# A change to a kernel

A Trainium2 kernel in Tile. Each change is traced through the code before it is run; then its result is given, and at the end why.

## The inputs

From the reference program:

~~~python
D_MODEL = 1024
BATCH = 1
SEQ = 2048
DEPTH = 1
GRID_W = 64
CTX_LEN = 256
D_MIX = D_MODEL
EPS = 1e-6
A_GROUPS = 4
A_WIDTH = D_MIX // 2
A_GROUP_DIM = A_WIDTH // A_GROUPS
CHUNK_A = 128
ROWS_PER_CHUNK = CHUNK_A // GRID_W
B_HEADS = 4
B_WIDTH = D_MIX - A_WIDTH
B_DV = B_WIDTH // B_HEADS
B_DK = B_DV // 2
B_KEY_WIDTH = B_HEADS * B_DK
GATE_RANK = 16
GATE_TAU = 16.0
CHUNK_B = 64
N_GROUPS = 8
EXPERTS_PER_GROUP = 8
N_EXPERTS = N_GROUPS * EXPERTS_PER_GROUP
TOP_K = 2
D_EXPERT = D_MODEL // 2
MOE_BLOCK = 128
OFF_AU = 0
OFF_AV = OFF_AU + A_WIDTH
OFF_BQ = OFF_AV + A_WIDTH
OFF_BR = OFF_BQ + B_KEY_WIDTH
OFF_BK = OFF_BR + B_WIDTH
OFF_BV = OFF_BK + B_KEY_WIDTH
OFF_BG = OFF_BV + B_WIDTH
D_IN = OFF_BG + 2 * GATE_RANK
kernel_name = 'hymba_gmlp_gla_hmoe_dit'
_drawn_inputs = setup_inputs
def setup_inputs(seed: int = 0) -> dict:
    key = jax.random.key(seed)
    ks = jax.random.split(key, 32)
    L, D = DEPTH, D_MODEL
    nrm = lambda k, shape, s: jax.random.normal(k, shape, jnp.float32) * s
    return {
        'x': nrm(ks[0], (BATCH, SEQ, D), 1.0),
        'c': nrm(ks[1], (BATCH, D), 1.0),
        'ctx': nrm(ks[2], (BATCH, CTX_LEN, D), 1.0),
        'c_ctx': nrm(ks[3], (D,), 1.0),
        'w_mod': nrm(ks[4], (L, D, 6 * D), 0.5 * D ** -0.5),
        'b_mod': nrm(ks[5], (L, 6 * D), 0.01),
        'g_norm1': 1.0 + nrm(ks[6], (L, D), 0.01),
        'w_in': nrm(ks[7], (L, D, D_IN), D ** -0.5),
        'ln_v_g': 1.0 + nrm(ks[8], (L, A_WIDTH), 0.01),
        'ln_v_b': nrm(ks[9], (L, A_WIDTH), 0.01),
        'w_sp': nrm(ks[10], (L, A_GROUPS, CHUNK_A, CHUNK_A), CHUNK_A ** -0.5),
        'b_sp': 1.0 + nrm(ks[11], (L, A_GROUPS, CHUNK_A), 0.01),
        'w_gate_up': nrm(ks[12], (L, 2, GATE_RANK, B_KEY_WIDTH), GATE_RANK ** -0.5),
        'b_gate': nrm(ks[13], (L, 2, B_KEY_WIDTH), 0.01),
        'g_gla': 1.0 + nrm(ks[14], (L, B_WIDTH), 0.01),
        'w_out': nrm(ks[15], (L, D_MIX, D), D_MIX ** -0.5),
        'g_norm2': 1.0 + nrm(ks[16], (L, D), 0.01),
        'w_router_g': nrm(ks[17], (L, D, N_GROUPS), D ** -0.5),
        'b_router_g': nrm(ks[18], (L, N_GROUPS), 0.01),
        'w_router_e': nrm(ks[19], (L, D, N_EXPERTS), D ** -0.5),
        'b_router_e': nrm(ks[20], (L, N_EXPERTS), 0.01),
        'w1': nrm(ks[21], (L, N_EXPERTS, D, D_EXPERT), D ** -0.5),
        'w3': nrm(ks[22], (L, N_EXPERTS, D, D_EXPERT), D ** -0.5),
        'w2': nrm(ks[23], (L, N_EXPERTS, D_EXPERT, D), D_EXPERT ** -0.5),
        'g_final': 1.0 + nrm(ks[24], (D,), 0.01),
    }
def setup_inputs(seed=0):
    import zlib
    import numpy as np
    out = dict(_drawn_inputs(seed))
    spreads = {}
    factors = {'ctx': 6.405,
     'c_ctx': 8.0,
     'b_mod': 4.192,
     'g_norm1': 8.0,
     'ln_v_g': 8.0,
     'ln_v_b': 8.0,
     'b_sp': 8.0,
     'b_gate': 8.0,
     'g_gla': 8.0,
     'g_norm2': 8.0,
     'b_router_g': 8.0,
     'b_router_e': 25.258,
     'g_final': 31.505}
    for name, (base, spread) in spreads.items():
        noise = np.random.default_rng([zlib.crc32(name.encode()), seed]).standard_normal(out[name].shape)
        drawn = base * np.exp(spread * noise) if base else spread * noise
        out[name] = __import__('jax').numpy.asarray(drawn.astype(out[name].dtype))
    for name, factor in factors.items():
        out[name] = (out[name] * factor).astype(out[name].dtype)
    return out
~~~

## The kernel

This version passes the check below. Parts that the changes do not touch are left out, as marked.

~~~python
from contextlib import ExitStack
import concourse.bass as bass
import concourse.tile as tile
from concourse import mybir
from concourse._compat import with_exitstack
F32 = mybir.dt.float32
F32R = mybir.dt.float32r
BF = mybir.dt.bfloat16
I32 = mybir.dt.int32
U32 = mybir.dt.uint32
AF = mybir.ActivationFunctionType
OP = mybir.AluOpType
AX = mybir.AxisListType
P = 128
S, D, LC = 2048, 1024, 256
KD = D // P
NT, NCT = S // P, LC // P
NP, NCP = NT // 2, NCT // 2
H, DK, DV, CB = 4, 64, 128, 64
G, NE, EG, F = 8, 64, 8, 512
KF = F // P
EPS = 1e-6
RS_C = 2.0 ** -65.56
@with_exitstack
def kernel_body(ctx: ExitStack, tc: tile.TileContext, a: dict, out: bass.AP):
# ... lines 26 to 28 left out
    const = ctx.enter_context(tc.tile_pool(name="const", bufs=1))
    dram = ctx.enter_context(tc.tile_pool(name="dram", bufs=1, space=bass.MemoryType.DRAM))
    ps1 = ExitStack()
    psp = ps1.enter_context(tc.tile_pool(name="ps", bufs=1, space=bass.MemoryType.PSUM))
    wa = ctx.enter_context(tc.tile_pool(name="wa", bufs=14))
    wb = ctx.enter_context(tc.tile_pool(name="wb", bufs=16))
    p1s = ExitStack()
    p1k = p1s.enter_context(tc.tile_pool(name="p1k", bufs=1))
    p1x = p1s.enter_context(tc.tile_pool(name="p1x", bufs=4))
    NB = {"tp": 2, "mm": 4, "aux": 2}
    def pt(tag, shape, name):
        return psp.tile(list(shape), F32, name=name, tag=tag, bufs=NB[tag])
    def dt(name, shape):
        return dram.tile(list(shape), F32, name=name)
# ... lines 43 to 51 left out
    def rsqrt(sm, dst, src, scale, n):
        x = sm.tile([P, n], F32, name="rs_x", tag=f"rs_x{n}", bufs=2)
        t = sm.tile([P, n], F32, name="rs_t", tag=f"rs_t{n}", bufs=2)
        vec.tensor_scalar(x, src, scale, EPS, op0=OP.mult, op1=OP.add)
        vec.tensor_scalar(t.bitcast(I32), x.bitcast(I32), 1, 0x7FFFFFFF,
                          op0=OP.logical_shift_right, op1=OP.bitwise_xor)
        vec.tensor_scalar(dst, t, RS_C, None, op0=OP.mult)
        for _ in range(3):
            vec.scalar_tensor_tensor(t, dst, -0.5, dst, op0=OP.mult, op1=OP.mult)
            vec.tensor_tensor(t, t, x, op=OP.mult)
            vec.scalar_tensor_tensor(dst, t, 1.5, dst, op0=OP.add, op1=OP.mult)
    def split_w(raw, hi, lo):
        act.activation(hi, raw, AF.Copy)
        vec.tensor_tensor(lo, raw, hi.bitcast(F32), op=OP.subtract)
    def mm3(o, lh, ll, wh, wl, start, stop):
        pe.matmul(o, lh, wh, start=start, stop=False)
        pe.matmul(o, lh, wl, start=False, stop=False)
        pe.matmul(o, ll, wh, start=False, stop=stop)
    def wraw(stg, src, n, per, cols, tag="x", bufs=2):
        out_ = []
        for k0 in range(0, n, per):
            m = min(per, n - k0)
            raw = stg.tile([P, m, cols], F32, name="raw", tag=tag, bufs=bufs)
            sp.dma_start(out=raw, in_=src[:, k0:k0 + m])
            out_.append(raw)
        return out_
    def wsplit1(raw, wp, hs, ls):
        m, cols = raw.shape[1], raw.shape[2]
        hi = wp.tile([P, m, cols], F32R, name="hi", tag="w")
        lo = wp.tile([P, m, cols], F32R, name="lo", tag="w")
        split_w(raw, hi, lo)
        hs += [hi[:, i] for i in range(m)]
        ls += [lo[:, i] for i in range(m)]
    def cload(name, shape, src=None, dt=F32, p=const):
        t = p.tile(list(shape), dt, name=name)
        sp.dma_start(out=t, in_=a[name] if src is None else src)
        return t
    es = ExitStack()
    wk = es.enter_context(tc.tile_pool(name="p1a", bufs=1))
    XT = {}
    def xload(pr):
        isc = pr < 0
        XT[pr] = []
        for t in range(2):
            x = wk.tile([P, D], F32, name="x", tag="x", bufs=2)
            r0 = (2 * (pr + NCP if isc else pr) + t) * P
            sp.dma_start(out=x, in_=(a["ctx"] if isc else a["x"])[r0:r0 + P])
            XT[pr].append(x)
    cs = cload("cs", [P, KD, 2])
# ... lines 101 to 103 left out
    sig = const.tile([P, KD, 2], F32, name="sig")
    act.activation(sig, cs, AF.Silu)
    aT = const.tile([P, KD, 2], F32, name="aT")
    shT = const.tile([P, KD, 2], F32, name="shT")
    mrow = wa.tile([2, 2, 512], F32, name="mrow0", tag="w"), wa.tile([2, 2, 512], F32, name="mrow1", tag="w")
    bmod = wa.tile([2, D], F32, name="bmod0", tag="w"), wa.tile([2, D], F32, name="bmod1", tag="w")
# ... lines 110 to 112 left out
    mtile = [wb.tile([P, D], F32, name="wt", tag="w") for _ in range(2 * KD)]
# ... lines 114 to 118 left out
    wup = p1k.tile([33, H, 2, DK], F32, name="wup")
# ... lines 120 to 125 left out
    dec = p1k.tile([P, 2 * (NT + NCT), H], F32, name="dec")
# ... lines 127 to 129 left out
    zgT = [wk.tile([33, P], F32, name=f"zgT{i}") for i in range(2)]
    for z in zgT:
        vec.memset(z[32:33], 1.0)
    sf = [wk.tile([64, 512], F32, name=f"sf{i}") for i in range(2)]
    vec.memset(sf[0], 0.0)
    tt = wk.tile([P, 4, P], F32, name="tt")
    wsp = wk.tile([P, 4, P], F32, name="wsp")
    lng = wk.tile([P, 4], F32, name="lng")
    nsf = 0
    def xnorm(pr):
        ss = wk.tile([P, 2], F32, name="ss", tag="ss")
        for t in range(2):
            sq = wk.tile([P, D], BF, name="sq", tag="ke")
            act.activation(sq, XT[pr][t], AF.Square, accum_out=ss[:, t:t + 1])
        rs = wk.tile([P, 2], F32, name="rs", tag="rs")
        rsqrt(wk, rs, ss, 1.0 / D, 2)
        for t in range(2):
            vec.tensor_scalar(XT[pr][t], XT[pr][t], rs[:, t:t + 1], None, op0=OP.mult)
    XH, XL = {}, {}
    def xhl_new(pr, g):
        for X, n in ((XH, "xh"), (XL, "xl")):
            if g == 0:
                X[pr] = []
            X[pr].append(p1x.tile([P, 2, 256], F32R, name=n, tag=n))
        return XH[pr][-1], XL[pr][-1]
    def xtr(pr, g):
        isc = pr < 0
# ... lines 157 to 162 left out
        xf = wk.tile([P, 2, 256], F32, name="xf", tag="xf", bufs=2)
        j = 1 if isc else 0
        for i in range(2):
            c = 2 * g + i
# ... lines 167 to 169 left out
        if not isc:
            pool.dma_start(out=xD[pr, :, 2 * g:2 * g + 2], in_=xf)
    KG, PV, KZ, VV, LA, PB, PR, KDt, KE = ({} for _ in range(9))
    def lhs(pr, t, k):
        ts = slice(t * P, (t + 1) * P)
        return XH[pr][k // 2][:, k % 2, ts], XL[pr][k // 2][:, k % 2, ts]
    def kv_mm(pr, t, k0, k1):
        ti = 2 * pr + t
# ... lines 178 to 184 left out
        if k1 == KD:
            KZ[ti] = wk.tile([P, 288], F32, name="kz", tag="kz", bufs=2)
            act.activation(KZ[ti], KG[ti], AF.Copy)
            VV[ti] = wk.tile([P, 512], F32, name="vv", tag="vv", bufs=2)
# ... lines 189 to 191 left out
    def zg_t(ti):
        pz = pt("tp", [32, P], "pz")
        pe.transpose(pz, KZ[ti][:, 256:288], ident)
        vec.tensor_copy(zgT[ti % 2][0:32], pz)
    def lg_mm(ti):
        lg = pt("aux", [P, 512], "lg")
        pe.matmul(lg, zgT[ti % 2], wup_f, start=True, stop=True)
        LA[ti] = wk.tile([P, 512], F32, name="la", tag="la")
        e1 = wk.tile([P, 512], F32, name="e1", tag="e1")
        act.activation(e1, lg, AF.Abs)
        act.activation(e1, e1, AF.Exp, scale=-1.0)
        act.activation(e1, e1, AF.Ln, bias=1.0)
        vec.scalar_tensor_tensor(LA[ti], lg, 0.0, e1, op0=OP.min, op1=OP.subtract)
    def pb_mm(ti):
        isc = ti < 0
        ci = 2 * (ti + NCT)
        la = LA[ti]
        lav = la.rearrange("p (h d k) -> p d h k", h=H, d=2)
        pr_ = pt("aux", [P, 2, H, DK], "pr_")
        pe.matmul(pr_[:, 0], str_f, lav[:, 0], start=True, stop=True)
        pe.matmul(pr_[:, 1], str_b, lav[:, 1], start=True, stop=True)
        if not isc:
            pb = pt("aux", [P, 2, H, DK], "pb")
            pe.matmul(pb[:, 0], tri_f, lav[:, 0], start=True, stop=True)
            pe.matmul(pb[:, 1], tri_b, lav[:, 1], start=True, stop=True)
        pd = pt("tp", [P, H, 2], "pd")
        for h in range(H):
            pe.matmul(pd[:, h], la[:, h * P:(h + 1) * P], chm, start=True, stop=True)
        kk = KZ[ti][:, 0:256].rearrange("p (h k) -> p h k", h=H)
        er = wk.tile([P, 2, H, DK], F32, name="er", tag="er")
        act.activation(er, pr_, AF.Exp)
        KDt[ti] = wk.tile([P, H, 2, DK], F32, name="kd", tag="kd")
        for d in range(2):
            vec.tensor_tensor(KDt[ti][:, :, d], kk, er[:, d], op=OP.mult)
        if not isc:
            en = wk.tile([P, 2, H, DK], F32, name="en", tag="e1")
            act.activation(en, pb, AF.Exp, scale=-1.0)
            KE[ti] = wk.tile([P, H, 2, DK], F32, name="ke", tag="ke")
            for d in range(2):
                vec.tensor_tensor(KE[ti][:, :, d], kk, en[:, d], op=OP.mult)
            eb = wk.tile([P, 512], F32, name="eb", tag="eb")
# ... lines 233 to 235 left out
    def pk_tr(ti):
        pk = pt("aux", [P, 512], "pk")
        for h in range(H):
            pe.transpose(pk[:, h * P:(h + 1) * P], KE[ti][:, h].rearrange("p d k -> p (d k)"), ident)
        kt = wk.tile([P, 512], F32, name="kt", tag="kt")
        vec.tensor_copy(kt, pk)
        pool.dma_start(out=kveD[ti, :, 0:512], in_=kt)
    def pkv_mm(ti):
        nonlocal nsf
        ci = 2 * (ti + NCT)
        for c in range(2):
            cc = slice(64 * c, 64 * c + 64)
            pkv = pt("aux", [P, 512], "pkv")
            for h in range(H):
                hs = slice(h * P, (h + 1) * P)
                pe.matmul(pkv[:, hs], KDt[ti][cc, h].rearrange("p d k -> p (d k)"), VV[ti][cc, hs],
                          start=True, stop=True)
            s0, s1 = sf[nsf % 2], sf[(nsf + 1) % 2]
            nsf += 1
            if ti >= 0:
                pool.dma_start(out=sD[2 * ti + c], in_=s0)
            kb = wk.tile([P, 512], F32, name="kb", tag="kb", bufs=2)
# ... lines 258 to 263 left out
    PU, PAV, GU, GA = {}, {}, {}, {}
    def u_mm(pr, cp, i):
        if i == 0:
            PU[pr, cp] = pt("mm", [P, 2, 256], "pu")
        cs_ = slice((2 * cp + i) * P, (2 * cp + i + 1) * P)
        for k in range(KD):
            mm3(PU[pr, cp][:, i], uh[k][:, cs_], ul[k][:, cs_], XH[pr][k // 2][:, k % 2], XL[pr][k // 2][:, k % 2],
                k == 0, k == KD - 1)
    def u_gelu(pr, cp):
        GU[cp] = wk.tile([P, 2, 256], F32, name="gu", tag="gu", bufs=2)
        act.activation(GU[cp], PU[pr, cp], AF.Gelu_apprx_tanh)
    def av_mm(pr, t, k0, k1):
        if k0 == 0:
            PAV[t] = pt("mm", [P, 512], "pav")
        for k in range(k0, k1):
            lh, ll = lhs(pr, t, k)
            mm3(PAV[t], lh, ll, ah[k], al[k], k == 0, k == KD - 1)
    def av_ln(t):
        ga = GA[t] = wk.tile([P, 4, P], F32, name="ga", tag="ga", bufs=2)
        act.activation(ga, PAV[t], AF.Gelu_apprx_tanh)
        st = wk.tile([P, 4, 6], F32, name="st", tag="st")
        mv = wk.tile([P, 4, 2], F32, name="mv", tag="mv")
# ... lines 286 to 289 left out
        rs = wk.tile([P, 4], F32, name="rs4", tag="rs4")
# ... lines 291 to 293 left out
    def psx_mm(pr, t):
        ti, ga = 2 * pr + t, GA[t]
        ts = slice(t * P, (t + 1) * P)
        psx = pt("aux", [P, 4, P], "psx")
        for g in range(4):
            pe.matmul(psx[:, g], ga[:, g], wsp[:, g], start=True, stop=True)
        mf = wk.tile([P, 4, P], F32, name="mf", tag="mf")
        for g in range(4):
            vec.scalar_tensor_tensor(mf[:, g], psx[:, g], lng[:, g:g + 1], tt[:, g], op0=OP.mult, op1=OP.add)
        for cp in range(2):
            vec.tensor_tensor(mf[:, 2 * cp:2 * cp + 2], mf[:, 2 * cp:2 * cp + 2], GU[cp][:, :, ts], op=OP.mult)
        pool.dma_start(out=mxD[ti, :, 0:4], in_=mf)
# ... lines 306 to 320 left out
    vec.scalar_tensor_tensor(aT, pmt[:, KD:], 1.0, g1T[:, :, None].to_broadcast([P, KD, 2]), op0=OP.add, op1=OP.mult)
    kgs = [lambda i=i: wsplit1(raw_kg[i], wa, kgh, kgl) for i in range(3)]
    vs = [lambda i=i: wsplit1(raw_v[i], wa, vh, vl) for i in range(4)]
    for f in (kgs[0], vs[0], vs[1], kgs[1], vs[2], kgs[2], vs[3]):
        f()
# ... lines 326 to 329 left out
    def ua_load(i):
        src, k = (a["w_u"], i) if i < KD else (a["w_av"], i - KD)
        raw = wk.tile([P, 512], F32, name="raw", tag="gu" if i % 4 < 2 else "ga", bufs=2)
        sp.dma_start(out=raw, in_=src[:, k])
        raw_ua.append(raw)
    def ua_split(i):
        hs, ls = (uh, ul) if i < 4 else (ah, al)
        hi = wb.tile([P, 2, 512], F32R, name="hi", tag="w")
        lo = wb.tile([P, 2, 512], F32R, name="lo", tag="w")
        for j in range(2):
            split_w(raw_ua[2 * i + j], hi[:, j], lo[:, j])
            hs.append(hi[:, j])
            ls.append(lo[:, j])
    lnb = wk.tile([P, 512], F32, name="lnb", tag="eb")
    bsp = wk.tile([1, 512], F32, name="bsp", tag="mf")
# ... lines 345 to 366 left out
    for g in range(4):
        pe.matmul(ptt[:, g], lnb[:, g * P:(g + 1) * P], wsp[:, g], start=True, stop=False)
        pe.matmul(ptt[:, g], ones[0:1], bsp[:, g * P:(g + 1) * P], start=False, stop=True)
    vec.tensor_copy(tt, ptt)
    ua_split(3)
# ... lines 372 to 378 left out
    for pr in range(NP):
# ... lines 380 to 382 left out
        if pr:
            psx_mm(pr - 1, 0)
        else:
            pkv_mm(-1)
        kv_mm(pr, 1, 0, 2)
# ... lines 388 to 394 left out
        if nx:
            xnorm(pr + 1)
        else:
            raw_q = wraw(wk, a["w_q"], KD, 4, 256)
            raw_r = wraw(wk, a["w_r"], KD, 2, 512)
# ... lines 400 to 425 left out
    T = NT - 1
# ... lines 427 to 437 left out
    QP, RP = {}, {}
    def q_mm(ti):
        QP[ti] = pt("mm", [P, 256], "pq")
        for k in range(KD):
            mm3(QP[ti], *lhs(ti // 2, ti % 2, k), qh[k], ql[k], k == 0, k == KD - 1)
    def r_mm(ti, k0, k1):
        if k0 == 0:
            RP[ti] = pt("mm", [P, 512], "prr")
        for k in range(k0, k1):
            mm3(RP[ti], *lhs(ti // 2, ti % 2, k), rh[k], rl[k], k == 0, k == KD - 1)
# ... lines 448 to 453 left out
    for e in range(NE):
        if e + 1 < NE:
            seq += [(e + 1, k) for k in range(KD)]
        seq += [(e, KD + k) for k in range(KF)]
    W, WT = {}, []
    NW, NR = 27, 28
    def wload(n):
        for m in range(len(W), min(n, len(seq))):
            if m < NR:
                WT.append((wa if m < 14 else wb if m < NW else wk).tile([P, D], F32, name=f"we{m}", tag="w" if m < NW else f"we{m}"))
            e, k = seq[m]
            W[e, k] = WT[m % NR]
            sp.dma_start(out=W[e, k], in_=a["w_e"][e, :, k * D:(k + 1) * D])
    es = ExitStack()
    wk = es.enter_context(tc.tile_pool(name="p1c", bufs=1))
    atf = wk.tile([P, H, P], F32, name="atf")
    atb = wk.tile([P, H, P], F32, name="atb")
    pool.memset(atf, 0.0)
    pool.memset(atb, 0.0)
    sc = [wk.tile([P, 512], F32, name=f"sc{i}") for i in range(5)]
    pool.memset(sc[0][64:128], 0.0)
    nsb = 0
    def back(ci):
        nonlocal nsb
        s0, s1 = sc[nsb % 5], sc[(nsb + 1) % 5]
        nsb += 1
        kb = wk.tile([P, 512], F32, name="kbb", tag="kbb", bufs=2)
        sp.dma_start(out=kb[64:128], in_=kvbD[ci])
        for h in range(H):
            hs = slice(h * P, (h + 1) * P)
            pool.tensor_scalar(s1[64:128, hs], s0[64:128, hs], dec[64:128, ci, h:h + 1], None, op0=OP.mult)
        pool.tensor_tensor(s1[64:128], s1[64:128], kb[64:128], op=OP.add)
    KVE, SS, QE, QT, AT, SR, PO, BO, XF = ({} for _ in range(9))
    def c_x(pr):
        XF[pr] = []
        for i in range(2):
            xf = wk.tile([P, 4, 256], F32, name="xfc", tag="x", bufs=2)
            sp.dma_start(out=xf, in_=xD[pr, :, 4 * i:4 * i + 4])
            XF[pr].append(xf)
    def c_split(pr, g):
        split_w(XF[pr][g // 2][:, 2 * (g % 2):2 * (g % 2) + 2], *xhl_new(pr, g))
    def c_kv(ti):
        KVE[ti] = [wk.tile([P, 512], F32, name=f"kve{i}", tag=f"kve{i}", bufs=2) for i in range(3)]
        for i in (2, 0, 1):
            sp.dma_start(out=KVE[ti][i], in_=kveD[ti, :, i * 512:(i + 1) * 512])
    def c_st(ti):
        SS[ti] = [None, None]
        for c in (1, 0):
            n = 2 * ti + c
            SS[ti][c] = sc[nsb % 5]
            sp.dma_start(out=sc[nsb % 5][0:64], in_=sD[n])
            if n:
                back(n + 2 * NCT)
    def c_q(ti):
        pq = QP[ti]
        qe = QE[ti] = wk.tile([P, H, 2, DK], F32, name="qe", tag="qe")
        ebv = KVE[ti][2].rearrange("p (d h k) -> p d h k", d=2, h=H)
        for d in range(2):
            vec.scalar_tensor_tensor(qe[:, :, d], pq.rearrange("p (h k) -> p h k", h=H), DK ** -0.5, ebv[:, d],
                                     op0=OP.mult, op1=OP.mult)
    def c_r(ti):
        SR[ti] = wk.tile([P, 512], F32, name="sr", tag="sr", bufs=2)
        act.activation(SR[ti], RP[ti], AF.Silu)
    def c_qt(ti):
        pqt = pt("tp", [P, H, P], "pqt")
        for h in range(H):
            pe.transpose(pqt[:, h], QE[ti][:, h].rearrange("p d k -> p (d k)"), ident)
        QT[ti] = wk.tile([P, H, P], F32, name="qt", tag="qt", bufs=2)
        act.activation(QT[ti], pqt, AF.Copy)
    def c_att(ti):
# ... lines 524 to 527 left out
        for h in range(H):
            pe.matmul(paf[:, h], kt[0:64, h], qt[0:64, h], start=True, stop=True)
        for h in range(H):
            pe.matmul(pab[:, h], kt[64:128, h], qt[64:128, h], start=True, stop=True)
        vec.copy_predicated(atf, msk[:, 0:1].to_broadcast([P, H, P]), paf)
        vec.copy_predicated(atb, msk[:, 1:2].to_broadcast([P, H, P]), pab)
        AT[ti] = wk.tile([P, H, P], F32, name="at", tag="at")
        vec.tensor_tensor(AT[ti], atf, atb, op=OP.add)
    def c_o(ti):
        po = PO[ti] = pt("aux", [P, H, P], "po")
        qt = QT[ti]
        for h in range(H):
            hs = slice(h * P, (h + 1) * P)
            pe.matmul(po[:, h], AT[ti][:, h], KVE[ti][1][:, hs], start=True, stop=False, skip_group_check=True)
            for c in range(2):
                pe.matmul(po[64 * c:64 * c + 64, h], qt[:, h, 64 * c:64 * c + 64], SS[ti][c][:, hs],
                          start=False, stop=True, skip_group_check=True)
        ss = wk.tile([P, H], F32, name="ss4", tag="ss4")
        jk = wk.tile([P, H, P], BF, name="jk", tag="mfc")
        for h in range(H):
            act.activation(jk[:, h], po[:, h], AF.Square, accum_out=ss[:, h:h + 1])
        rs = wk.tile([P, H], F32, name="rs4c", tag="rs4c")
        rsqrt(wk, rs, ss, 1.0 / DV, H)
        bo = BO[ti] = wk.tile([P, H, P], F32, name="bo", tag="bo")
# ... lines 552 to 554 left out
    def c_bt(ti):
        pbt = pt("tp", [P, H, P], "pbt")
        for h in range(H):
            pe.transpose(pbt[:, h], BO[ti][:, h], ident)
        mf = wk.tile([P, H, P], F32, name="mfc", tag="mfc")
        for h in range(H):
            act.activation(mf[:, h], pbt[:, h], AF.Copy, scale=ggl[:, h:h + 1])
        pool.dma_start(out=mxD[ti, :, 4:8], in_=mf)
    MW, RO = {}, {}
    def mod2_load(i):
        for k in range(2 * i, 2 * i + 2):
            wt = MW[k // KD, k % KD] = wb.tile([P, D], F32, name="wt2", tag="w")
            sp.dma_start(out=wt, in_=a["w_modB"][k // KD, k % KD])
    macc = None
    g1b = wk.tile([P, D], F32, name="g1b")
    def mod2(i):
        nonlocal macc
        grp, k0 = i // 4, (i % 4) * 2
        if k0 == 0:
            macc = wk.tile([P, D], F32, name="macc", tag="macc")
            vec.memset(macc, 0.0)
            sp.dma_start(out=macc[0:1], in_=a["b_mod"][:, (2 + grp) * D:(3 + grp) * D])
        for k in range(k0, k0 + 2):
            wt = MW.pop((grp, k))
            vec.scalar_tensor_tensor(macc, wt, sig[:, k, 0:1], macc, op0=OP.mult, op1=OP.add)
    def mod2_mm(i):
        grp, k0 = i // 4, (i % 4) * 2
        if k0 == 6:
            bct = g1b if grp == 0 else wa.tile([P, D], F32, name="bct", tag="w")
            if grp == 2:
                gn2 = wb.tile([P, D], F32, name="gn2", tag="w")
                sp.dma_start(out=gn2, in_=a["g_norm2"].to_broadcast([P, D]))
            for j in range(2):
                c = slice(j * 512, (j + 1) * 512)
                pm = pt("mm", [P, 512], "pm2")
                pe.matmul(pm, ones, macc[:, c], start=True, stop=True)
                if grp == 2:
                    vec.scalar_tensor_tensor(bct[:, c], pm, 1.0, gn2[:, c], op0=OP.add, op1=OP.mult)
                else:
                    vec.tensor_copy(bct[:, c], pm)
            if grp:
                pool.dma_start(out=bcD[grp:grp + 1], in_=bct[0:1])
    oh_, ol_ = [], []
    def wo_load(k):
        RO[k] = wa.tile([P, D], F32, name="rawo", tag="w")
        sp.dma_start(out=RO[k], in_=a["w_o"][:, k])
        pool.tensor_tensor(RO[k], RO[k], g1b, op=OP.mult)
    def wo(k):
        raw = RO.pop(k)
        hi = wb.tile([P, D], F32R, name="hi", tag="w")
        lo = wb.tile([P, D], F32R, name="lo", tag="w")
        split_w(raw, hi, lo)
        oh_.append(hi)
        ol_.append(lo)
# ... lines 609 to 661 left out
    MX = {}
    mf = wk.tile([P, KD, P], F32, name="mfd", tag="x", bufs=2)
    sp.dma_start(out=mf, in_=mxD[T])
    MX[T] = [wa.tile([P, KD, P], F32R, name=f"mx{i}", tag="w") for i in range(2)]
# ... lines 666 to 668 left out
    coh = const.tile([P, NE], F32, name="coh")
    vec.memset(coh, 0.0)
    es = ExitStack()
    wk = es.enter_context(tc.tile_pool(name="p1d", bufs=1))
    bc = [wk.tile([P, D], F32, name=f"bc{i}") for i in range(2)]
    wr = wk.tile([P, KD, G + NE], F32, name="wr")
    br = wk.tile([P, G + NE], F32, name="br")
    XR, HH, HN, HT = ({} for _ in range(4))
    def d_load(ti):
        mf = wk.tile([P, KD, P], F32, name="mfd", tag="x", bufs=2)
        sp.dma_start(out=mf, in_=mxD[ti])
        mh = wk.tile([P, KD, P], F32R, name="mhd", tag="mhd", bufs=2)
        ml = wk.tile([P, KD, P], F32R, name="mld", tag="mld", bufs=2)
        act.activation(mh, mf, AF.Copy)
        pool.tensor_tensor(ml, mf, mh.bitcast(F32), op=OP.subtract)
        MX[ti] = mh, ml
    def d_x(ti):
        x = XR[ti] = wk.tile([P, D], F32, name="xd", tag="xd", bufs=2)
        sp.dma_start(out=x, in_=a["x"][ti * P:(ti + 1) * P])
# ... lines 688 to 692 left out
    ti_f = wk.tile([P, 512, 2], F32, name="ti_f", tag="hn")
    pool.iota(ti_f[:, :, 0].rearrange("p (a b) -> p a b", b=P), pattern=[[0, 4], [1, P]], base=S,
              channel_multiplier=0, allow_small_or_imprecise_dtypes=True)
    pool.memset(ti_f[:, :, 1], 0.0)
    for i in range(2):
        pool.dma_start(out=tabD.rearrange("(p i r) c -> i p (r c)", p=P, i=2)[i],
                       in_=ti_f.rearrange("p r c -> p (r c)"))
    zz = wk.tile([P, D], F32, name="zz", tag="hd", bufs=2)
    pool.memset(zz, 0.0)
    pool.dma_start(out=accD[S:S + P], in_=zz)
    tok = wk.tile([P, NT], F32, name="tok")
    pool.iota(tok, pattern=[[P, NT]], base=0, channel_multiplier=1, allow_small_or_imprecise_dtypes=True)
    def d_mix(ti, j):
        mh, ml = MX[ti]
        if j == 0:
            HH[ti] = wk.tile([P, D], F32, name="hd", tag="hd", bufs=2)
        c = slice(j * 512, (j + 1) * 512)
        pm = pt("mm", [P, 512], "pmx")
        for k in range(KD):
            mm3(pm, mh[:, k], ml[:, k], oh_[k][:, c], ol_[k][:, c], k == 0, k == KD - 1)
        vec.tensor_tensor(HH[ti][:, c], pm, XR[ti][:, c], op=OP.add)
    def d_norm(ti):
        h = HH[ti]
        pool.dma_start(out=accD[ti * P:(ti + 1) * P], in_=h)
        ss = wk.tile([P, 1], F32, name="ssd", tag="ssd")
        act.activation(XR[ti], h, AF.Square, accum_out=ss)
        rs = wk.tile([P, 1], F32, name="rsd", tag="rsd")
        rsqrt(wk, rs, ss, 1.0 / D, 1)
        hn = HN[ti] = wk.tile([P, D], F32, name="hn", tag="hn")
        vec.scalar_tensor_tensor(hn, h, rs, a2b, op0=OP.mult, op1=OP.mult)
        pool.tensor_tensor(hn, hn, sh2b, op=OP.add)
        pool.dma_start(out=hnD[ti * P:(ti + 1) * P], in_=hn)
    def d_tr(ti):
        ht = HT[ti] = wk.tile([P, KD, P], F32, name="ht", tag="ht")
        for q in range(2):
            tp = pt("tp", [P, 4, P], "tpd")
            for i in range(4):
                c = 4 * q + i
                pe.transpose(tp[:, i], HN[ti][:, c * P:(c + 1) * P], ident)
            act.activation(ht[:, 4 * q:4 * q + 4], tp, AF.Copy)
    RT = {}
    sm = lambda n, w=1, dt=F32: wk.tile([P, w], dt, name=n, tag=n)
    def d_route(ti):
# ... lines 736 to 739 left out
        L = wk.tile([P, G + NE], F32, name="L", tag="L")
# ... lines 741 to 748 left out
        og, mk = sm("og", 8), wk.tile([P, G, EG], F32, name="mk", tag="mk")
# ... lines 750 to 761 left out
        m2, i2, f2 = sm("m2", 8), sm("i2", 8, U32), sm("f2")
        vec.max(m2, le2)
        vec.max_index(i2, m2, le2)
        vec.tensor_copy(f2, i2[:, 0:1])
        df, e2 = sm("df"), sm("e2")
        vec.tensor_tensor(df, m2[:, 0:1], m1[:, 0:1], op=OP.subtract)
        act.activation(e2, df, AF.Exp)
        oh = [wk.tile([P, NE], F32, name=f"oh{i}", tag=f"oh{i}") for i in range(2)]
        ef = [sm("ef0"), sm("ef1")]
        for i, f in enumerate((f1, f2)):
            vec.scalar_tensor_tensor(ef[i], gif, 8.0, f, op0=OP.mult, op1=OP.add)
            vec.tensor_scalar(oh[i], iota, ef[i], None, op0=OP.is_equal)
        ot = wk.tile([P, NE], F32, name="ot", tag="ot")
        vec.tensor_tensor(ot, oh[0], oh[1], op=OP.add)
        RT[ti] = e2, se, ot, oh, ef
    def d_rank(ti):
        e2, se, ot, oh, ef = RT[ti]
        dn, g0 = sm("dn"), sm("g0")
        prk = pt("aux", [P, NE], "prk")
        pe.matmul(prk, low, ot, start=True, stop=False)
        pe.matmul(prk, ones, coh, start=False, stop=True)
        vec.scalar_tensor_tensor(dn, e2, 1.0, se, op0=OP.add, op1=OP.mult)
        vec.reciprocal(g0, dn)
        pairs = [wk.tile([P, 2], F32, name=f"pair{i}", tag=f"pair{i}", bufs=2) for i in range(2)]
        for i in range(2):
            pool.tensor_copy(pairs[i][:, 0:1], tok[:, ti:ti + 1])
        vec.tensor_copy(pairs[0][:, 1:2], g0)
        vec.tensor_tensor(pairs[1][:, 1:2], g0, e2, op=OP.mult)
        vec.tensor_tensor(coh, coh, ot, op=OP.add)
        for i in range(2):
            rk, rr, ri = sm(f"rk{i}"), sm(f"rr{i}"), wk.tile([P, 1], I32, name=f"ri{i}", tag=f"ri{i}", bufs=2)
            vec.tensor_tensor(oh[i], oh[i], prk, op=OP.mult)
            vec.tensor_reduce(rk, oh[i], axis=AX.X, op=OP.add)
            vec.scalar_tensor_tensor(rr, ef[i], float(S), rk, op0=OP.mult, op1=OP.add)
            vec.tensor_copy(ri, rr)
            pool.indirect_dma_start(out=tabD, out_offset=bass.IndirectOffsetOnAxis(ap=ri, axis=0),
                                    in_=pairs[i], in_offset=None)
    for it in range(NT):
        ti = T - it
        d_x(ti)
        if it + 1 < NT:
            d_load(ti - 1)
        if it == 4:
            wload(14)
        d_mix(ti, 0)
        if it >= 3:
            d_rank(ti + 3)
        if it >= 2:
            d_route(ti + 2)
        d_mix(ti, 1)
        if it:
            d_tr(ti + 1)
        d_norm(ti)
    d_rank(2)
    d_route(1)
    d_tr(0)
    d_rank(1)
    d_route(0)
    d_rank(0)
    es.close()
    NB2 = 2 * NE
    idx = const.tile([P, NB2], I32, name="idx")
    gate = const.tile([P, NB2], F32, name="gate")
    nblk = const.tile([1, NE], I32, name="nblk")
    which = const.tile([1, NE + 1], I32, name="which")
    ps1.close()
    es = ExitStack()
    psp = es.enter_context(tc.tile_pool(name="pse", bufs=2, space=bass.MemoryType.PSUM))
    wk = es.enter_context(tc.tile_pool(name="moe", bufs=1))
    g2b = wk.tile([P, D], F32, name="g2b")
    xgr = [wk.tile([P, D], F32R, name=f"xg{i}", tag=f"xg{i}") for i in range(2)]
    xgr.append(wb.tile([P, D], F32R, name="xg2", tag="w"))
    xqr = [wk.tile([P, D], F32R, name="xq0"), wb.tile([P, D], F32R, name="xq1", tag="w")]
    xg, xq = ([x.bitcast(F32) for x in xs] for xs in (xgr, xqr))
    y2 = wb.tile([P, D], F32, name="y2", tag="w")
    for x in xg + xq:
        pool.memset(x, 0.0)
    wload(NR)
    sp.dma_start(out=g2b, in_=bcD[3:4].to_broadcast([P, D]))
    tb = wk.tile([NE, 2 * P, 2], F32, name="tb", tag="ye")
    sp.dma_start(out=tb.rearrange("e s c -> e (s c)"), in_=tabD.rearrange("(e r) c -> e (r c)", e=NE)[:, 0:4 * P])
    pi = psp.tile([P, 2, 2, NE], F32, name="pi", tag="py")
    for b in range(2):
        for i in range(2):
            pe.transpose(pi[:, i, b], tb[:, b * P:(b + 1) * P, i], ident[0:NE, 0:NE])
    pc = psp.tile([P, NE], F32, name="pc", tag="th")
    pe.matmul(pc, ones, coh, start=True, stop=True)
    vec.tensor_copy(idx, pi[:, 0].rearrange("p b e -> p (b e)"))
    vec.tensor_copy(gate, pi[:, 1].rearrange("p b e -> p (b e)"))
    ci_ = wk.tile([1, NE], I32, name="ci_")
    vec.tensor_scalar(ci_, pc[0:1], float(P - 1), None, op0=OP.add)
    vec.tensor_scalar(nblk, ci_, 7, None, op0=OP.logical_shift_right)
    mor = wk.tile([1, NE + 2], F32, name="mor", tag="sh2")
    pair = wk.tile([1, NE + 1], F32, name="pair", tag="she")
    vec.memset(mor, 0.0)
    vec.tensor_scalar(mor[:, 1:NE + 1], pc[0:1], float(P), None, op0=OP.is_gt)
    vec.scalar_tensor_tensor(pair, mor[:, 1:], -2.0, mor[:, 0:NE + 1], op0=OP.mult, op1=OP.mult)
    vec.scalar_tensor_tensor(pair, mor[:, 0:NE + 1], 3.0, pair, op0=OP.mult, op1=OP.add)
    vec.tensor_tensor(which, pair, mor[:, 1:], op=OP.add)
    col = lambda t, e: t[:, e:e + 1]
    BOUND = "a count of at most S rows over blocks of P"
    def gath(x, ix):
        pool.indirect_dma_start(out=x, out_offset=None, in_=hnD,
                                in_offset=bass.IndirectOffsetOnAxis(ap=ix, axis=0),
                                bounds_check=S - 1, oob_is_err=False)
    xhl = [wk.tile([P, KD, P], F32R, name=n) for n in ("xhe", "xle")]
    def xprep(x, hl):
        xh, xl = hl
        tp = [psp.tile([P, 4, P], F32, name="tpe", tag="tpe") for _ in range(2)]
        for c in range(KD):
            pe.transpose(tp[c // 4][:, c % 4], x[:, c * P:(c + 1) * P], ident)
        for q in range(2):
            qs = slice(4 * q, 4 * q + 4)
            act.activation(xh[:, qs], tp[q], AF.Copy)
            vec.tensor_tensor(xl[:, qs], tp[q], xh[:, qs].bitcast(F32), op=OP.subtract)
        return hl
    def wsplit(raw, i, u, bufs):
        wh = wk.tile([P, 512], F32R, name="whe", tag="whe" + u, bufs=bufs)
        wl = wk.tile([P, 512], F32R, name="wle", tag="wle" + u, bufs=bufs)
        split_w(raw[:, i * 512:(i + 1) * 512], wh, wl)
        return wh, wl
    def splits(seq, n, split):
        pos = {v: i for i, v in enumerate(seq)}
        done, m = {}, 0
        def get(*v, n=n):
            nonlocal m
            while m < min(pos[v] + n, len(seq)):
                done[seq[m]] = split(*seq[m])
                m += 1
            return done.pop(v) if n > 1 else None
        get.split = lambda: m // 2
        return get
    LA, LX, LH = 6, 3, 4
    half = lambda l: [(e, k, i) for e, k in l for i in range(2)]
    ahead = splits(half(seq), LA, lambda e, k, i: wsplit(W[e, k], i, "", LA))
    def again(e, k0, k1):
        return splits(half([(e, k) for k in range(k0, k1)]), LX, lambda e, k, i: wsplit(W[e, k], i, "2", LX))
    def reload(e, k, i):
        wh = wk.tile([P, 512], F32R, name="whe", tag="whe2", bufs=LX)
        wl = wk.tile([P, 512], F32R, name="wle", tag="wle2", bufs=LX)
        raw = y2[:, F:]
        pool.dma_start(out=raw, in_=a["w_e"][e, :, k * D + i * 512:k * D + (i + 1) * 512])
        split_w(raw, wh, wl)
        return wh, wl
    def mm1(e, xx, ws=ahead, th=None):
        xh, xl = xx
        pa = [psp.tile([P, F], F32, name="pa", tag="pa") for _ in range(2)]
        for k in range(KD):
            if k == 2 and th is not None:
                hsplit(th, hx)
            for i in range(2):
                mm3(pa[i], xh[:, k], xl[:, k], *ws(e, k, i), k == 0, k == KD - 1)
        return pa
    def glu(pa, sh=None):
        if sh is None:
            sh = wk.tile([P, F], F32, name="she", tag="she")
        act.activation(sh, pa[0], AF.Silu)
        vec.tensor_tensor(sh, sh, pa[1], op=OP.mult)
        return sh
    hx = [wk.tile([P, KF, P], F32R, name=n) for n in ("hhe", "hle")]
    def hprep(sh, hx):
        th = psp.tile([P, KF, P], F32, name="th", tag="th")
        for i in range(KF):
            pe.transpose(th[:, i], sh[:, i * P:(i + 1) * P], ident)
        if hx is not None:
            hsplit(th, hx)
        return th
    def hsplit(th, hx):
        hh, hl = hx
        act.activation(hh, th, AF.Copy)
        vec.tensor_tensor(hl, th, hh.bitcast(F32), op=OP.subtract)
    def mm2(e, hx, py, k0, k1, ws=ahead):
        hh, hl = hx
        for k in range(k0, k1):
            for i in range(2):
                mm3(py[i], hh[:, k], hl[:, k], *ws(e, KD + k, i), k == 0, k == KF - 1)
    def pyt(tag="py"):
        return [psp.tile([P, 512], F32, name="py", tag=tag) for _ in range(2)]
    def yevac(py, gt, y=None):
        if y is None:
            y = wk.tile([P, D], F32, name="ye", tag="ye")
        for i in range(2):
            act.activation(y[:, i * 512:(i + 1) * 512], py[i], AF.Copy, scale=gt)
        pool.tensor_tensor(y, y, g2b, op=OP.mult)
        return y
    def scat(y, ix):
        pool.indirect_dma_start(out=accD, out_offset=bass.IndirectOffsetOnAxis(ap=ix, axis=0),
                                in_=y, in_offset=None, bounds_check=S + P - 1, oob_is_err=True,
                                compute_op=OP.add)
    sh2 = wk.tile([P, F], F32, name="sh2", tag="sh2")
    hx2 = [wk.tile([P, KF, P], F32R, name=n) for n in ("hh2", "hl2")]
    def more(e):
        n = nc.values_load(nblk[0:1, e:e + 1], engines=[mybir.EngineType.Pool], min_val=0, max_val=S // P,
                           skip_runtime_bounds_check_because=BOUND)
        with tc.If(n > 1, preferred_fallthrough_block=False):
            gath(xq[e % 2], col(idx, NE + e))
    def extra1(e, x, ws, sh):
        xh, xl = (t.rearrange("p (k n) -> p k n", k=KD) for t in (xgr[e % 3], xqr[e % 2]))
        tp = [psp.tile([P, 4, P], F32, name="tpx", tag="pa") for _ in range(2)]
        for c in range(KD):
            pe.transpose(tp[c // 4][:, c % 4], x[:, c * P:(c + 1) * P], ident)
        for q in range(2):
            ws(e, 0, q, n=1)
            qs = slice(4 * q, 4 * q + 4)
            act.activation(xh[:, qs], tp[q], AF.Copy)
            vec.tensor_tensor(xl[:, qs], tp[q], xh[:, qs].bitcast(F32), op=OP.subtract)
        glu(mm1(e, (xh, xl), ws), sh)
    def extra2(e, sh, hx, ws, ix, gt):
        ws(e, KD, 1, n=1)
        hprep(sh, hx)
        py = pyt("pa")
        mm2(e, hx, py, 0, KF, ws)
        scat(yevac(py, gt, y2), ix)
    def count(t, e, m):
        return nc.values_load(t[0:1, e:e + 1], min_val=0, max_val=m, skip_runtime_bounds_check_because=BOUND)
    def extras(e):
        x = xq[(e + 1) % 2]
        w = count(which, e + 1, 3)
        with tc.If(w > 0, preferred_fallthrough_block=False):
            if e >= 0:
                with tc.If(w > 1, preferred_fallthrough_block=False):
                    extra2(e, sh2, hx2, again(e, KD, KD + KF), col(idx, NE + e), col(gate, NE + e))
            if e + 1 < NE:
                with tc.If(w < 3, preferred_fallthrough_block=True):
                    extra1(e + 1, x, again(e + 1, 0, KD), sh2)
                    n = count(nblk, e + 1, S // P)
                    with tc.If(n > 2, preferred_fallthrough_block=False):
                        with tc.For_i(2, n, 1) as i:
                            tb2 = wk.tile([P, 2], F32, name="tb2")
                            pool.dma_start(out=tb2, in_=tabD[bass.ds(i * P + (e + 1) * S, P)])
                            ix2 = wk.tile([P, 1], I32, name="ix2")
                            pool.tensor_copy(ix2, tb2[:, 0:1])
                            gath(x, ix2)
                            rl2 = lambda *v, n=0: None if n else reload(*v)
                            extra1(e + 1, x, rl2, y2[:, 0:F])
                            extra2(e + 1, y2[:, 0:F], hx2, rl2, ix2, tb2[:, 1:2])
    for e in range(3):
        gath(xg[e], col(idx, e))
        if e < 2:
            more(e)
    sh = glu(mm1(0, xprep(xg[0], xhl)))
    xx = xprep(xg[1], xhl)
    th = hprep(sh, None)
    extras(-1)
    done = KD
    wload(min(done, ahead.split()) + NR)
    gath(xg[0], col(idx, 3))
    more(2)
    for e in range(NE):
        if e + 1 < NE:
            sh = glu(mm1(e + 1, xx, th=th))
        else:
            hsplit(th, hx)
        py = pyt()
        mm2(e, hx, py, 0, 1, lambda e, k, i: ahead(e, k, i, n=LH - i))
        extras(e)
        if e + 2 < NE:
            xx = xprep(xg[(e + 2) % 3], xhl)
        if e + 4 < NE:
            gath(xg[(e + 4) % 3], col(idx, e + 4))
        if e + 3 < NE:
            more(e + 3)
        done += KD + KF
        wload(min(done, ahead.split()) + NR)
        mm2(e, hx, py, 1, 2)
        wload(min(done, ahead.split()) + NR)
        mm2(e, hx, py, 2, 3)
        wload(min(done, ahead.split()) + NR)
        if e + 1 < NE:
            th = hprep(sh, None)
        mm2(e, hx, py, 3, KF)
        scat(yevac(py, col(gate, e)), col(idx, e))
    es.close()
    with tc.tile_pool(name="fin", bufs=1) as wk:
        gf = wk.tile([P, D], F32, name="gf")
        hf = [wk.tile([P, D], F32, name=f"hf{i}") for i in range(NT)]
        for h, ti in zip(hf, range(NT)):
            sp.dma_start(out=h, in_=accD[ti * P:(ti + 1) * P])
            if ti == 1:
                sp.dma_start(out=gf, in_=a["g_final"].to_broadcast([P, D]))
        for g in range(0, NT, 2):
            ss = wk.tile([P, 2], F32, name="ssf", tag="ssf", bufs=2)
            for i in range(2):
                sq = wk.tile([P, D], BF, name="sqf", tag="sqf")
                act.activation(sq, hf[g + i], AF.Square, accum_out=ss[:, i:i + 1])
            rs = wk.tile([P, 2], F32, name="rsf", tag="rsf", bufs=2)
            rsqrt(wk, rs, ss, 1.0 / D, 2)
            for i in range(2):
                h = hf[g + i]
                vec.scalar_tensor_tensor(h, h, rs[:, i:i + 1], gf, op0=OP.mult, op1=OP.mult)
                sp.dma_start(out=out[(g + i) * P:(g + i + 1) * P], in_=h)
def _layout(inp):
    import numpy as np
    A = {k: np.asarray(v) for k, v in inp.items()}
    kmaj = lambda w: w.reshape(KD, P, -1).transpose(1, 0, 2)
    z = {}
    z["x"] = A["x"].reshape(S, D)
    z["ctx"] = A["ctx"].reshape(LC, D)
    z["cs"] = np.stack([A["c"].reshape(KD, P).T, A["c_ctx"].reshape(KD, P).T], axis=-1)
    wm = A["w_mod"][0].reshape(KD, P, 6, D).transpose(2, 0, 1, 3)
    z["w_modA"], z["w_modB"] = wm[0:2], wm[2:6]
    z["b_mod"] = A["b_mod"].reshape(1, 6 * D)
    z["g1T"] = A["g_norm1"][0].reshape(KD, P).T
    w = kmaj(A["w_in"][0])
    z["w_u"], z["w_av"], z["w_q"], z["w_r"] = w[:, :, 0:512], w[:, :, 512:1024], w[:, :, 1024:1280], w[:, :, 1280:1792]
    z["w_kg"] = np.concatenate([w[:, :, 1792:2048], w[:, :, 2560:2592]], axis=2)
    z["w_v"] = w[:, :, 2048:2560]
    z["lngT"] = A["ln_v_g"][0].reshape(4, P).T
    z["ln_v_b"] = A["ln_v_b"]
    z["w_spT"] = A["w_sp"][0].transpose(2, 0, 1)
    z["b_sp"] = A["b_sp"].reshape(1, 512)
    z["w_gate_up"] = A["w_gate_up"][0]
    z["b_gate"] = A["b_gate"][0]
    z["gglT"] = A["g_gla"][0].reshape(H, P).T
    z["w_o"] = kmaj(A["w_out"][0])
    z["g_norm2"] = A["g_norm2"]
    z["w_r72"] = kmaj(np.concatenate([A["w_router_g"][0], A["w_router_e"][0]], axis=1))
    z["b_r72"] = np.concatenate([A["b_router_g"], A["b_router_e"]], axis=1)
    w13 = np.concatenate([A["w1"][0].reshape(NE, KD, P, F), A["w3"][0].reshape(NE, KD, P, F)], axis=3)
    w2 = A["w2"][0].reshape(NE, KF, P, D)
    z["w_e"] = np.concatenate([w13, w2], axis=1).transpose(0, 2, 1, 3).reshape(NE, P, 12 * D)
    z["g_final"] = A["g_final"].reshape(1, D)
    j, i = np.meshgrid(np.arange(P), np.arange(P), indexing="ij")
    same = j // CB == i // CB
    inv = 1.0 / 16.0
    z["cst"] = np.concatenate([
        (j == i) * 1.0, (same & (j <= i)) * inv, (same & (j >= i)) * inv,
        (same & (j > i)) * inv, (same & (j < i)) * inv, (j < i) * 1.0, np.ones((P, P))], axis=1).astype(np.float32)
    z["msk"] = np.stack([same & (j <= i), same & (j >= i)], axis=1).astype(np.int32)
    z["chm"] = ((np.arange(P)[:, None] // CB == np.arange(2)[None]) * inv).astype(np.float32)
    z["iota"] = np.tile(np.arange(NE, dtype=np.float32), (P, 1))
    return {k: np.ascontiguousarray(v) for k, v in z.items()}
def kernel(**inputs):
    import numpy as _np
    import concourse.bacc as _bacc
    import concourse.tile as _tile
    from concourse.bass_utils import run_bass_kernel_spmd as _run
    z = _layout(inputs)
    nc = _bacc.Bacc("TRN2", target_bir_lowering=False, num_devices=1)
    arrays, aps = {}, {}
    for name, v in z.items():
        arrays[f"in_{name}_dram"] = v
        aps[name] = nc.dram_tensor(f"in_{name}_dram", v.shape, mybir.dt.from_np(v.dtype), kind="ExternalInput").ap()
    out = nc.dram_tensor("out_0_dram", (S, D), F32, kind="ExternalOutput").ap()
    with _tile.TileContext(nc) as tc:
        kernel_body(tc, aps, out)
    r = _run(nc, [arrays], core_ids=[0])
    return _np.asarray(r.results[0]["out_0_dram"]).reshape(1, S, D)
~~~

## The check

Each version is built for the chip and then run in the instruction-level simulator with its race detector on. The run must end, and the outputs must be finite and agree with the reference within bounds. A version can fail by a data race, a semaphore race, a deadlock, NaN or inf, wrong values, a read of memory that it has not written, or a refusal by the build. The simulator fills memory that was never written with NaN and refuses most reads of bytes that still belong to an earlier tile. Tile gives a tile its slot at its first write; tiles of one tag take their slots in the order in which the code first writes them, while other ready work may be reordered; a deadlock over slots is found when the kernel is built.

## Change 1, to the kernel above

~~~diff
--- before.py
+++ after.py
@@ -885,13 +885,16 @@
         done, m = {}, 0
         def get(*v, n=n):
             nonlocal m
+            if n == 0:
+                return done[v]
             while m < min(pos[v] + n, len(seq)):
                 done[seq[m]] = split(*seq[m])
                 m += 1
             return done.pop(v) if n > 1 else None
         get.split = lambda: m // 2
+        get.drop = done.pop
         return get
-    LA, LX, LH = 6, 3, 4
+    LA, LX, LH, MID = 6, 3, 4, 2
     half = lambda l: [(e, k, i) for e, k in l for i in range(2)]
     ahead = splits(half(seq), LA, lambda e, k, i: wsplit(W[e, k], i, "", LA))
     def again(e, k0, k1):
@@ -955,7 +958,7 @@
                            skip_runtime_bounds_check_because=BOUND)
         with tc.If(n > 1, preferred_fallthrough_block=False):
             gath(xq[e % 2], col(idx, NE + e))
-    def extra1(e, x, ws, sh):
+    def extra1(e, x, ws, sh, mid=None):
         xh, xl = (t.rearrange("p (k n) -> p k n", k=KD) for t in (xgr[e % 3], xqr[e % 2]))
         tp = [psp.tile([P, 4, P], F32, name="tpx", tag="pa") for _ in range(2)]
         for c in range(KD):
@@ -965,25 +968,26 @@
             qs = slice(4 * q, 4 * q + 4)
             act.activation(xh[:, qs], tp[q], AF.Copy)
             vec.tensor_tensor(xl[:, qs], tp[q], xh[:, qs].bitcast(F32), op=OP.subtract)
+        if mid:
+            mid()
         glu(mm1(e, (xh, xl), ws), sh)
-    def extra2(e, sh, hx, ws, ix, gt):
-        ws(e, KD, 1, n=1)
-        hprep(sh, hx)
+        hprep(sh, hx2)
+    def extra2(e, ws, ix, gt):
         py = pyt("pa")
-        mm2(e, hx, py, 0, KF, ws)
+        mm2(e, hx2, py, 0, KF, ws)
         scat(yevac(py, gt, y2), ix)
     def count(t, e, m):
         return nc.values_load(t[0:1, e:e + 1], min_val=0, max_val=m, skip_runtime_bounds_check_because=BOUND)
-    def extras(e):
+    def extras(e, mid=lambda: None):
         x = xq[(e + 1) % 2]
         w = count(which, e + 1, 3)
-        with tc.If(w > 0, preferred_fallthrough_block=False):
+        with tc.If(w > 0, preferred_fallthrough_block=False) as some:
             if e >= 0:
                 with tc.If(w > 1, preferred_fallthrough_block=False):
-                    extra2(e, sh2, hx2, again(e, KD, KD + KF), col(idx, NE + e), col(gate, NE + e))
+                    extra2(e, again(e, KD, KD + KF), col(idx, NE + e), col(gate, NE + e))
             if e + 1 < NE:
-                with tc.If(w < 3, preferred_fallthrough_block=True):
-                    extra1(e + 1, x, again(e + 1, 0, KD), sh2)
+                with tc.If(w < 3, preferred_fallthrough_block=True) as first:
+                    extra1(e + 1, x, again(e + 1, 0, KD), sh2, mid)
                     n = count(nblk, e + 1, S // P)
                     with tc.If(n > 2, preferred_fallthrough_block=False):
                         with tc.For_i(2, n, 1) as i:
@@ -994,7 +998,14 @@
                             gath(x, ix2)
                             rl2 = lambda *v, n=0: None if n else reload(*v)
                             extra1(e + 1, x, rl2, y2[:, 0:F])
-                            extra2(e + 1, y2[:, 0:F], hx2, rl2, ix2, tb2[:, 1:2])
+                            extra2(e + 1, rl2, ix2, tb2[:, 1:2])
+                        hprep(sh2, hx2)
+                with first.Else():
+                    mid()
+            else:
+                mid()
+        with some.Else():
+            mid()
     for e in range(3):
         gath(xg[e], col(idx, e))
         if e < 2:
@@ -1014,7 +1025,10 @@
             hsplit(th, hx)
         py = pyt()
         mm2(e, hx, py, 0, 1, lambda e, k, i: ahead(e, k, i, n=LH - i))
-        extras(e)
+        extras(e, lambda: mm2(e, hx, py, 1, MID, lambda *v: ahead(*v, n=0)))
+        for k in range(1, MID):
+            for i in range(2):
+                ahead.drop((e, KD + k, i))
         if e + 2 < NE:
             xx = xprep(xg[(e + 2) % 3], xhl)
         if e + 4 < NE:
@@ -1023,10 +1037,9 @@
             more(e + 3)
         done += KD + KF
         wload(min(done, ahead.split()) + NR)
-        mm2(e, hx, py, 1, 2)
-        wload(min(done, ahead.split()) + NR)
-        mm2(e, hx, py, 2, 3)
-        wload(min(done, ahead.split()) + NR)
+        for k in range(MID, 3):
+            mm2(e, hx, py, k, k + 1)
+            wload(min(done, ahead.split()) + NR)
         if e + 1 < NE:
             th = hprep(sh, None)
         mm2(e, hx, py, 3, KF)
~~~

### Trace

1. The hunks in order.
- `splits.get`: `n == 0` returns `done[v]` without popping; `get.drop = done.pop`; `MID = 2`. Touches the `done` dict of `ahead`, tags `whe`/`wle`, bufs `LA` = 6.
- `extra1`: gains `mid`, called between the `xh`/`xl` split and `mm1`; `hprep(sh, hx2)` moves here from `extra2`. PSUM tags `pa`, `th`, `py`; `hx2`.
- `extra2`: loses `ws(e, KD, 1, n=1)` and `hprep`; reads `hx2` directly.
- `extras`: `mid` passed in; `hprep(sh2, hx2)` added after the `For_i`; `first.Else()`, Python `else`, `some.Else()` each call `mid()`.
- Main loop: `mm2(e, hx, py, 1, 2)` moves into `extras` as `mid`; keys `(e, 9, i)` dropped afterwards; remaining `mm2` calls become a loop over `range(2, 3)`; one `wload` call fewer.

2. Are the keys `(e, 9, 0)` and `(e, 9, 1)` in `done` when `mid` is traced? In `half(seq)`, let p be the position of `(e, 8, 0)`. The call `ahead(e, 8, 0, n=4)` needs splits up to m = p+4, covering (8,0), (8,1), (9,0), (9,1). The call `ahead(e, 8, 1, n=3)` has pos+n = p+4, adding nothing. Earlier, `mm1(e+1)` at (e+1, 7, 1), position p-1, n=6, reached m = p+5. For e = 63, `seq` follows (62, 11) with (63, 8): (62, 11, 1) at n=6 also reaches p+5. Both keys are present, written outside any `If`. `mid` is traced three times for e < 63 and twice for e = 63 and pops nothing; `drop` pops each key once. No KeyError arises.

3. Does `mid` run exactly once at run time? `which[j]` = 3·mor[j] + mor[j+1] − 2·mor[j]·mor[j+1], with `mor[j+1]` the overflow flag of expert j. For j = e+1: w = 0 neither, 1 only e+1, 2 both, 3 only e.
- w = 0: `some.Else()` runs it.
- w = 1: `extra1(..., mid)` runs it.
- w = 2: `extra2`, then `extra1` runs it.
- w = 3: `extra2`, then `first.Else()` runs it.
- e = 63: `mor[65]` = 0, so w is 0 or 3; Python `else` or `some.Else()`.
The inner `extra1` of the `For_i` has `mid=None`. `extras(-1)` uses the default lambda, leaving two empty `Else` bodies; whether the builder accepts an empty block, the Trainium skill does not say. Each `Else` follows its `with tc.If` directly in the source. Count on every path: one.

4. Is the accumulation in `py` disturbed? k = 0 has `start=True` before `extras`; `mid` has k = 1, `start=False`, `stop=False`; k = 3 stops. Pool `pse` has bufs=2 and tags `py`, `th`, `tpe`, `pa`: 4 × 2 = 8 banks. `py[0]`, `py[1]` hold both `py` banks. Inside `extras` the `start=True` matmuls write `pyt("pa")` and `pa`; transposes write `tpx` (tag `pa`) and `th`. The Trainium skill's page "PSUM — Partial Sum Buffer" states that a first matmul clears bits only in the bank of its output and that a second group started with `first_mm` in the same bank and quadrant while the first is still open would break the first. No second group lands in a `py` bank, so k = 1 adds onto set bits. The same page has matmuls completing in program order, so k = 0, 1, 2, 3 land in sequence.

5. Operands of `mid`: `hx[.][:, 1]` written by `hsplit(th, hx)` inside `mm1(e+1, xx, th=th)` at k = 2, or by the `else` for e = 63, before `extras`. The `mm1` inside `extra1` has `th=None` and does not write `hx`. Neighbours on PE: the `tpx` transposes before, `pa` matmuls after, different banks. Same dtypes and shapes as the moved call.

6. Slots of `whe`/`wle` (6). At `extras(e)` the unread tiles are (9,0), (9,1), (10,0). No `whe` tile is allocated in `extras`, which uses `whe2`. After it, `ahead(e, 10, 0)` at p+4 splits positions p+5 to p+9; the slot of p+j is that of p+j−6. Position p+8 takes the slot of (9,0), p+9 that of (9,1), whose readers now sit in the earlier `If` blocks. p+4 to p+9 is six live tiles, and p+4 is read right after. The previous code peaked the same way: p+2 to p+7. No cycle over slots.

7. The `th` tag, 2 slots. The main `th` for expert e+1 is allocated by `hprep(sh, None)` after `mm2(…, 2, 3)` and read at k = 2 of the next `mm1`, before the next `extras`. During `extras(e)` no main `th` is live, so `hprep` in `extra1`, in the loop, and after the loop each take a free slot and release it after `hsplit`. For `extras(-1)`: `th = hprep(sh, None)` is live across it and holds one slot. Inside, up to three `th` tiles are traced, one after another, each read at once by `hsplit`; they rotate through the one remaining slot, each waiting only on the previous `hsplit`. Before the change one such tile existed there (in the loop's `extra2`). `pc` (tag `th`) is released once `mor` and `ci_` have read it.

8. Is `hx2` right when `extra2(e)` reads it? `extra1(e, …, sh2)` in `extras(e-1)` writes `sh2`, then `hx2`. With n > 2 the loop overwrites `hx2` from `y2[:, 0:F]`, and the added `hprep(sh2, hx2)` restores it; `sh2` is not written in the loop. In `extras(e)` with w = 2, `extra2(e)` reads `hx2` before `extra1(e+1)` rewrites it, as separate `If` units with Tile's dependency on one tile. w > 1 implies mor of expert e, which made w of the previous call 1 or 2, so `extra1(e)` ran. In the loop, `hprep` reads `y2[:, 0:F]` before `reload` for k = 8 writes `y2[:, F:]` and `yevac` overwrites `y2`. Every read has its writer.

9. The removed `ws(e, KD, 1, n=1)` only prefetched two splits. Now `get(e, 8, 0)` with n = `LX` = 3 splits positions 0 to 2 into three `whe2` slots, pops 0; the next call splits 3 into the slot of 0 after its matmuls. With `rl2` the removed call returned None. No semaphore wait was written by hand there.

10. `wload` ring. `done` after iteration e is 8 + 12(e+1); `ahead.split()` is the lower bound. After `extras`, m = p+5, so loads reach index p/2 + 2 + 28, overwriting ring entries below (e, 10). After k = 2, m = p+11, split count p/2 + 5: entries up to (e+2, 0) are overwritten, and (e+2, 0) is split at p+8, p+9. Does `again(e+2, 0, KD)` in `extras(e+1)` need `W[e+2, 0]`? `done` caps it: p/2 for e is 8 + 12e + 8, and `done` = 12e + 20 = p/2 + 4, so only entries through (e, 11) are replaced. The cap and the final bound per iteration are unchanged; the dropped call only merges loads.

11. Weighing. Values, keys, slots and PSUM bits trace clean on all four w paths. The riskiest new access is `mid` accumulating into `py` and reading `whe`/`wle` from inside branches; `lambda *v: ahead(*v, n=0)` returns tiles already split before `extras`, and the `Else` lines give one run per path. What remains rests on builder behaviour not in the printed lines: empty `Else` bodies, one accumulation step traced in three branches, and `th` rotation in `extras(-1)`. The forecast is a pass.

Verdict before the run: it passes the check (chance of passing: 66 in 100).

### Result

The version deadlocked.

~~~text
DeadlockException: Deadlock detected!
Tile th_11434 (needed by I-11302, BassTileConditionalBlock from kernel.py::984) is waiting for a slot of tag 'th' (without tag= or offset=, a tile's tag is its name) of pool 'pse' (bufs=2); only 1 of that tag's slots is held (by th_11290), but this control-flow block can't start until as many are free as its body uses.
If the tiles on a line above must be live at the same time, raise bufs= for their tag or give some of them another tag.
  line 1119, in kernel: with _tile.TileContext(nc) as tc:
~~~

## Trying a fix

The message says that `th_11434`, needed by the conditional block I-11302 at line 984, lacks a slot of tag `th`: bufs=2, and `th_11290` holds one. Counting from the hunk header, line 984 is `with tc.If(w > 0, ...) as some`. Only `extras(-1)` is traced with a main `th` live, written by `th = hprep(sh, None)` and read in the first loop `mm1`, after the block. Before the change its body had one `th`, in the loop's `extra2`. Now it has three, and the block wants two free before it starts. The `hprep` moved into `extra1`, with the added `hprep(sh2, hx2)`, set this off. Step 7 assumed rotation in one slot. A repair must free both slots at entry. PSUM is full at eight banks, so the main transpose should follow `extras(-1)`, as it already follows `extras(e)` in the loop.

~~~diff
--- before.py
+++ after.py
@@ -1013,6 +1013,6 @@
     sh = glu(mm1(0, xprep(xg[0], xhl)))
     xx = xprep(xg[1], xhl)
+    extras(-1)
     th = hprep(sh, None)
-    extras(-1)
     done = KD
     wload(min(done, ahead.split()) + NR)
~~~

With the swap no main `th` is live at any `extras` call, so both slots can be free. `sh` of tag `she` now stays live across `extras(-1)`, but the body passes its own `sh` to `glu` and takes no `she` slot; the main loop does the same. If three tiles in the body counted as three slots, the block would still fail, but `whe2` already rotates many tiles over three. The branch accumulation into `py` remains untested. Chance of passing: 82 in 100.

The patched version passed the check.

The pass confirms that the slot cycle at `extras(-1)` is gone, and that no second build fault was hidden behind it; the patched version was not run on a chip. The patch cures the fault for the check and keeps `mid` and the moved `hprep`. It gives up one placement: expert 0's four transposes into `th` now follow the `extras(-1)` block. The loop's `extras(e)` already had that order, so it needs no mending. The try said that a repair must free both slots at entry; that was too strict, since a body that uses one `th` slot, as before the change, would also meet the rule.

## Why change 1 failed

The deciding rule comes from the message: for a tag whose tiles in the body are all allocated there, as `th` in `extras(-1)`, a control-flow block starts only once as many slots are free as its body uses, so one free slot does not do for a body that uses both, even if its tiles could take turns in one. The count does not go above `bufs`: the patched version has the same three `th` tiles in that body and builds with `bufs=2`. Before the change the body of `extras(-1)` held a single `th` tile, the one in the loop's `extra2`, since `if e >= 0` cuts the other `extra2`. That one fitted the slot that the main `th` left free.

On a chip. The build stops while the instructions are being ordered, so no program exists and nothing reaches a chip.

The trace in hindsight. Step 7 reached the place and closed it wrongly. It saw that the main `th` "is live across it and holds one slot" and counted the tiles in the body correctly, then said "they rotate through the one remaining slot, each waiting only on the previous `hsplit`". That treats a conditional block like straight-line code. The rule for a block's entry is in the message; the printed code showed what to hold against it: `bufs=2` on `pse`, one slot held until after the block, and more than one `hprep` in the body. Step 11 listed the rotation as open builder behaviour and still forecast a pass. Its statement that slots "trace clean on all four w paths" was false for tag `th` in `extras(-1)`. The empty `Else` bodies of step 3 remain in the patched version, and it built.

To carry over. When a change adds allocations of a pool tag inside a `tc.If` block, count the slots of that tag held at the block's entry by tiles whose readers come after the block, and check that the remaining free slots cover what the body uses, prologue calls included.
